# A change to a kernel

A Trainium2 kernel in raw Bass. Each change is traced through the code before it is run; then its result is given, and at the end why.

## The inputs

From the reference program:

~~~python
D_MODEL = 1024
BATCH = 1
SEQ = 2048
DEPTH = 1
MIX_WIDTH = D_MODEL
SSM_WIDTH = MIX_WIDTH // 2
CONV_WIDTH = MIX_WIDTH - SSM_WIDTH
SSM_GROUP = 16
SSM_N_GROUPS = SSM_WIDTH // SSM_GROUP
SSM_STATE = 64
CONV_HEAD_DIM = 64
CONV_N_HEADS = CONV_WIDTH // CONV_HEAD_DIM
CONV_K = 3
DT_MIN = 0.001
DT_MAX = 0.1
EPS = 1e-6
IN_COLS = 2 * SSM_WIDTH + 4 * CONV_WIDTH
GRID_W = 64
CTX_LEN = 256
D_MIX = D_MODEL
F_WIDTH = D_MIX // 4
N_FGROUPS = 4
FGROUP_DIM = F_WIDTH // N_FGROUPS
SSD_WIDTH = D_MIX - F_WIDTH
SSD_HEAD_DIM = 64
SSD_HEADS = SSD_WIDTH // SSD_HEAD_DIM
SSD_GROUPS = 4
HEADS_PER_GROUP = SSD_HEADS // SSD_GROUPS
D_STATE = 128
BC_WIDTH = SSD_GROUPS * D_STATE
CONV_DIM = SSD_WIDTH + 2 * BC_WIDTH
D_CONV = 7
CHUNK = 128
XBC_OFF = F_WIDTH + SSD_WIDTH
IN_WIDTH = XBC_OFF + CONV_DIM + 2 * SSD_HEADS
D_FF = -(-8 * D_MODEL // (3 * 256)) * 256
N_MOD = 6
_drawn_inputs = setup_inputs
def setup_inputs(seed=0):
    out = dict(first_inputs(seed))
    for name, value in second_inputs(seed + 1).items():
        if name != "x":
            out[name + "_2"] = value
    return out
def setup_inputs(seed=0):
    import zlib
    import numpy as np
    out = dict(_drawn_inputs(seed))
    spreads = {}
    factors = {'norm_gain': 2.893,
     'ssm_a_re': 64.0,
     'ssm_a_im': 41.312,
     'ssm_log_dt': 42.488,
     'ssm_b_re': 57.32,
     'ssm_b_im': 58.176,
     'ssm_c_re': 57.928,
     'ssm_c_im': 58.424,
     'ssm_d': 3.008,
     'b_glu': 187.088,
     'ctx_2': 43.432,
     'b_ada_2': 3.463,
     'conv_b_2': 8.0,
     'd_skip_2': 5.24,
     'c_ctx_2': 4.621}
    for name, (base, spread) in spreads.items():
        noise = np.random.default_rng([zlib.crc32(name.encode()), seed]).standard_normal(out[name].shape)
        drawn = base * np.exp(spread * noise) if base else spread * noise
        out[name] = __import__('jax').numpy.asarray(drawn.astype(out[name].dtype))
    for name, factor in factors.items():
        out[name] = (out[name] * factor).astype(out[name].dtype)
    return out
~~~

## The kernel

This version passes the check below. Parts that the changes do not touch are left out, as marked.

~~~python
from contextlib import ExitStack
import math
import numpy as np
import concourse.bass as bass
from concourse import mybir
F32 = mybir.dt.float32
F32R = mybir.dt.float32r
ALU = mybir.AluOpType
ACT = mybir.ActivationFunctionType
P = 128
D = 1024
KD = D // P
L = 2048
LC = 256
LT = L + LC
TILES = L // P
NB = 512
# ... lines 18 to 29 left out
FW = 256
FG = 64
SW = 768
HEADS, HD, SG, ST = 12, 64, 4, 128
HR = HEADS // SG
CONV_DIM = SW + 2 * SG * ST
XT_ = CONV_DIM // P
KC = 7
ROWLEN = 64
XBC = FW + SW
NCH = L // P
CCH = LC // P
FF = 2816
FT = FF // P
class Mem:
    def __init__(self, nc, stage):
        self.nc, self.stage, self.stack, self.sems = nc, stage, ExitStack(), []
    def sb(self, name, *shape):
        return self.stack.enter_context(self.nc.sbuf_tensor(f"{self.stage}_{name}", list(shape), F32))
    def sb_r(self, name, *shape):
        return self.stack.enter_context(self.nc.sbuf_tensor(f"{self.stage}_{name}", list(shape), F32R))
    def ps(self, name, *shape):
        return self.stack.enter_context(self.nc.psum_tensor(f"{self.stage}_{name}", list(shape), F32))
    def sem(self, name):
        self.sems.append(self.nc.alloc_semaphore(f"{self.stage}_{name}"))
        return self.sems[-1]
    def block(self):
        return self.stack.enter_context(self.nc.Block())
# ... lines 58 to 65 left out
def over(ap, shape):
    return ap.broadcast_to(list(shape))
def columns(vec, tiles):
    return vec.rearrange("(k p) -> p k", p=P)
def every_partition(vec, n=P):
    return vec.partition_broadcast(n)
def ahead(eng, n, prepare, finish):
    prepare(0, 0)
    with eng.Fori(0, n // 2 - 1) as i:
        for b in range(2):
            prepare(2 * i + b + 1, 1 - b)
            finish(2 * i + b, b)
    prepare(n - 1, 1)
    finish(n - 2, 0)
    finish(n - 1, 1)
def two_ahead(eng, n, first, second, finish, finish_first=False):
# ... lines 82 to 104 left out
        mm = nc.tensor.matmul(to, left[x], right[y], start=(first and p == 0), stop=(last and p == 2))
# ... lines 106 to 110 left out
        zeroed, made = m.sem("zeroed"), m.sem("made")
        block = m.block()
        @block.gpsimd
        def _(pool):
            nc.gpsimd.memset(ident[:, :], 0.0).then_inc(zeroed, 1)
            nc.gpsimd.memset(ones[:, :], 1.0).then_inc(made, 1)
            pool.wait_ge(zeroed, 1)
            nc.gpsimd.affine_select(out=ident[:, :], in_=ident[:, :], compare_op=ALU.not_equal, fill=1.0,
                                    base=0, pattern=[[-1, P]], channel_multiplier=1).then_inc(made, 1)
            pool.wait_ge(made, 2)
def norm_to_columns(nc, stage, src, tiles, hi, lo, col0, ident, gain, modulation=None):
# ... lines 122 to 132 left out
        ps = [m.ps(f"ps{i}", P, KD, P) for i in range(2)]
        vec = m.sem("vec")
        loaded = [m.sem(f"loaded{i}") for i in range(NX)]
        squared, rooted, inverted, scaled = m.sem("squared"), m.sem("rooted"), m.sem("inverted"), m.sem("scaled")
        turned, placed, shifted = m.sem("turned"), m.sem("placed"), m.sem("shifted")
        his, los = m.sem("his"), m.sem("los")
        ab, eps_set = m.sem("ab"), m.sem("eps_set")
        block = m.block()
        rows = src.rearrange("(t p) d -> t p d", p=P)
# ... lines 142 to 225 left out
        def _(pool):
            if modulation:
                pool.wait_ge(vec, 48)
                with pool.Fori(0, tiles // 2) as i:
                    for j in range(2):
                        t = 2 * i + j
                        pool.wait_ge(placed, t + 3)
                        nc.gpsimd.tensor_tensor(raw[:, j, :, :], raw[:, j, :, :], over(b[:, :, None], (P, KD, P)), ALU.add)\
                          .then_inc(shifted, 1)
        @block.tensor
        def _(pe):
            with pe.Fori(0, tiles // 2) as i:
                for j in range(2):
                    pe.wait_ge(scaled, 2 * i + j + 1)
                    pe.wait_ge(placed, 2 * i + j + 1)
                    for k in range(KD):
                        t = nc.tensor.transpose(ps[j][:, k, :], xn[:, j, k * P:(k + 1) * P], ident[:, :])
                    t.then_inc(turned, 1)
def short_convolution(nc, x_hi, x_lo, w_in, conv_w, out_t):
    with Mem(nc, "sc") as m:
# ... lines 246 to 249 left out
        hs = m.sb("hs", P, L)
        sz = m.sb("sz", P, 2, NB)
        y = m.sb("y", P, L)
        ps = [[m.ps(f"ps{i}{n}", P, NB) for n in range(LB)] for i in range(2)]
        taps_in, v_pad = m.sem("taps_in"), m.sem("v_pad")
        loaded = [m.sem(f"loaded{i}") for i in range(2)]
        (stored, free, his, los, proj, h_out, z_out, c_used, tap, b_used, half_z, z_used) = (m.sem(n) for n in (
            "stored", "free", "his", "los", "proj", "h_out", "z_out", "c_used", "tap", "b_used", "half_z", "z_used"))
        block = m.block()
        TILES_C = CW // P
        PARTS = 4
        H, C, B, Z = range(PARTS)
# ... lines 262 to 278 left out
        def _(sp):
            for k in range(3):
                sp.dma_start(taps[:, k, :], columns(conv_w[k, :], CW // P), allow_slow_non_contiguous=True)\
                  .then_inc(taps_in, 16)
            with sp.Fori(0, TILES_C) as j:
                for part in range(PARTS):
                    sp.wait_ge(los, PARTS * j + part + 1)
                    sp.dma_start(w[:, part % 2, :, :], wv[:, :, PART_AT[part], bass.ds(j * P, P)]).then_inc(loaded[part % 2], 16)
# ... lines 287 to 366 left out
        def _(pool):
            pool.sem_inc(free, 1)
            with pool.Fori(0, TILES_C) as j:
                pool.wait_ge(z_used, LB * j + 2 * LB)
                pool.dma_start(out_t[bass.ds(SSM_W // P + j, 1), :, :].rearrange("k p l -> p (k l)"), y[:, :]).then_inc(stored, 16)
                pool.wait_ge(stored, 16 * j + 16)
                pool.sem_inc(free, 1)
# ... lines 374 to 379 left out
        ps = [m.ps(f"ps{i}", P, NB) for i in range(2)]
        loaded = [m.sem(f"loaded{i}") for i in range(2)]
        stored, free = m.sem("stored"), m.sem("free")
        his, los, proj, gated, done = (m.sem(n) for n in ("his", "los", "proj", "gated", "done"))
        block = m.block()
        wv = w.rearrange("(k p) c -> p k c", p=P)
        @block.sync
        def _(sp):
            with sp.Fori(0, tiles // 2) as i:
                for b in range(2):
                    sp.wait_ge(los, 2 * i + b + 1)
                    sp.dma_start(wt[:, b, :, :], wv[:, :, bass.ds((2 * i + b) * P, P)]).then_inc(loaded[b], 16)
# ... lines 392 to 405 left out
        def _(act):
            nc.scalar.preload_act_table(ACT.Sigmoid)
            def prepare(e, b):
                act.wait_ge(loaded[b], 8 * (e - b) + 16)
                act.wait_ge(proj, (e + 1) * LB)
                nc.scalar.activation(w_hi[:, b, :, :], wt[:, b, :, :], ACT.Copy).then_inc(his, 1)
            def finish(e, b):
                for n in range(LB):
                    t = e * LB + n
                    act.wait_ge(proj, t + 2 * LB + 1)
                    act.wait_ge(done, t + 1)
                    nc.scalar.activation(sg[:, n % 2, :], ps[n % 2][:, :], ACT.Sigmoid).then_inc(gated, 1)
            ahead(act, tiles, prepare, finish)
# ... lines 419 to 422 left out
            def prepare(e, b):
                dve.wait_ge(his, e + 1)
                minus_hi(nc, w_lo[:, b, :, :], wt[:, b, :, :], w_hi[:, b, :, :]).then_inc(los, 1)
            def finish(e, b):
                dve.wait_ge(free, e + 1)
                for n in range(LB):
                    dve.wait_ge(gated, e * LB + n + 1)
                    nc.vector.tensor_tensor(y[:, b, n * NB:(n + 1) * NB], ps[n % 2][:, :], sg[:, n % 2, :], ALU.mult)\
                      .then_inc(done, 1)
# ... lines 432 to 466 left out
        pst = [m.ps(f"pst{i}", P, 4, P) for i in range(4)]
        psk = [m.ps(f"psk{i}", H1, 4, P) for i in range(4)]
        par, bld, cld, dld, chain_, act_done = (m.sem(n) for n in ("par", "bld", "cld", "dld", "chain", "act_done"))
        c_turned, w_turned, k_made, pe_free, w_ready, k_stored, t_loaded, k_pad = (
            m.sem(n) for n in ("c_turned", "w_turned", "k_made", "pe_free", "w_ready", "k_stored", "t_loaded", "k_pad"))
        uc_loaded = m.sem("uc_loaded")
        b_ready, q_ready, k_ready, for_act = (m.sem(n) for n in ("b_ready", "q_ready", "k_ready", "for_act"))
        block = m.block()
        (DT, X, MAG, TH, N, R, SIN, COS, DEN, QR, QI, T) = range(12)
# ... lines 476 to 504 left out
        def _(act):
            act.wait_ge(par, 96)
            nc.scalar.activation(sc[:, DT, :], dt[:, :], ACT.Exp).then_inc(act_done, 1)
            act.wait_ge(for_act, 1)
            nc.scalar.activation(sc[:, MAG, :], sc[:, X, :], ACT.Exp).then_inc(act_done, 1)
            act.wait_ge(for_act, 2)
            nc.scalar.activation(sc[:, SIN, :], sc[:, R, :], ACT.Sin).then_inc(act_done, 1)
            nc.scalar.activation(sc[:, COS, :], sc[:, N, :], ACT.Sin).then_inc(act_done, 1)
        @block.gpsimd
        def _(pool):
            nc.gpsimd.memset(kp[:, :, :], 0.0).then_inc(k_pad, 1)
# ... lines 516 to 518 left out
            def then(ins):
                n[0] += 1
                ins.then_inc(chain_, 1)
                dve.wait_ge(chain_, n[0])
# ... lines 523 to 663 left out
        ps = [m.ps(f"ps{i}", P, NB) for i in range(2)]
        pst = [m.ps(f"pst{i}", P, 4, P) for i in range(2)]
        w_in = [m.sem(f"w_in{i}") for i in range(WR)]
        stored = [m.sem(f"stored{i}") for i in range(2)]
        w_his, w_los, cut, cut_lo, proj, kept, turned, placed = (m.sem(n) for n in (
            "w_his", "w_los", "cut", "cut_lo", "proj", "kept", "turned", "placed"))
        block = m.block()
# ... lines 671 to 746 left out
        ps = [m.ps(f"ps{i}", P, 2, NC8) for i in range(4)]
# ... lines 748 to 751 left out
        made, kept = m.sem("made"), m.sem("kept")
# ... lines 753 to 762 left out
        loaded = [m.sem(f"loaded{i}") for i in range(2)]
        proj, copied, biased, stored = m.sem("proj"), m.sem("copied"), m.sem("biased"), m.sem("stored")
        block = m.block()
# ... lines 766 to 825 left out
        def _(pool):
            pool.wait_ge(gated, 1)
            nc.gpsimd.tensor_tensor(cc[:, :, :], cc[:, :, :], sg[:, :, :], ALU.mult).then_inc(ready, 1)
            recurrence(pool, nc.gpsimd, links[1], slice(QV, QP))
# ... lines 830 to 861 left out
        def _(dve):
            recurrence(dve, nc.vector, links[0], slice(0, QV))
            dve.wait_ge(b_in, 16)
            for part in range(4):
                cols = slice(part * (NM // 4), (part + 1) * (NM // 4))
                dve.wait_ge(copied, (part + 1) * (NM // NB // 4) + 2)
                nc.vector.tensor_tensor(row[:, cols], row[:, cols], bias[:, cols], ALU.add).then_inc(biased, 1)
# ... lines 869 to 871 left out
        ps = [m.ps(f"ps{i}", P, 4, P) for i in range(2)]
        pst = [m.ps(f"pst{i}", P, 4, P) for i in range(2)]
        made, kept, turned, placed = (m.sem(n) for n in ("made", "kept", "turned", "placed"))
        block = m.block()
# ... lines 876 to 914 left out
        def _(dve):
            for half in range(HALF):
                to = yt[:, :, half * P * T8:(half + 1) * P * T8].rearrange("p t (c j) -> p t j c", j=T8)
                for j in range(T8):
                    dve.wait_ge(turned, half * T8 + j + 1)
                    nc.vector.tensor_copy(to[:, :, j, :], pst[j % 2][:, :, :]).then_inc(placed, 1)
def s5_gate(nc, yt, w_glu, b_glu, silu_z, out_t):
    KS = SSM_W // P
# ... lines 923 to 928 left out
        ps = [m.ps(f"ps{i}", P, NB) for i in range(2)]
        loaded, biased = m.sem("loaded"), m.sem("biased")
        z_in = [m.sem(f"z_in{i}") for i in range(2)]
        stored = [m.sem(f"stored{i}") for i in range(2)]
        proj, gated, half_done, done = (m.sem(n) for n in ("proj", "gated", "half_done", "done"))
        block = m.block()
# ... lines 935 to 982 left out
def output_rows_1(nc, y_t, w_out, x, gain, x2):
    with Mem(nc, "or1") as m:
# ... lines 985 to 995 left out
        ps = [m.ps(f"ps{i}", P, D) for i in range(2)]
        g_in, eps_set = m.sem("g_in"), m.sem("eps_set")
# ... lines 998 to 1000 left out
        w_his, w_los, y_his, y_los, proj, added, squared, rooted, inverted, normed, stored, free = (
            m.sem(n) for n in ("w_his", "w_los", "y_his", "y_los", "proj", "added", "squared", "rooted", "inverted", "normed",
                               "stored", "free"))
        block = m.block()
# ... lines 1005 to 1049 left out
            def prepare(t, b):
                act.wait_ge(y_in[b], 8 * (t - b) + 16)
                act.wait_ge(proj, t + 1)
                nc.scalar.activation(y_hi[:, b, :, :], y[:, b, :, :], ACT.Copy).then_inc(y_his, 1)
            def finish(t, b):
                act.wait_ge(added, t + 3)
                nc.scalar.activation(junk[:, :], h[:, b, :], ACT.Square, accum_out=stat[:, b, 0:1]).then_inc(squared, 1)
                act.wait_ge(squared, t + 1)
                nc.scalar.activation(stat[:, b, 1:2], stat[:, b, 0:1], ACT.Sqrt, scale=1.0 / D, bias=eps[:, :])\
                  .then_inc(rooted, 1)
            ahead(act, TILES, prepare, finish)
        @block.vector
        def _(dve):
# ... lines 1063 to 1069 left out
            def prepare(t, b):
                dve.wait_ge(y_his, t + 1)
                nc.vector.tensor_tensor(y_lo[:, b, :, :], y[:, b, :, :], y_hi[:, b, :, :].bitcast(F32), ALU.subtract)\
                  .then_inc(y_los, 1)
# ... lines 1074 to 1094 left out
def convolved_projection(nc, h_hi, h_lo, w, conv_w, conv_b, xbc):
    with Mem(nc, "cp") as m:
# ... lines 1097 to 1100 left out
        rows, half = L // ROWLEN, KC // 2
# ... lines 1102 to 1107 left out
        ps = [m.ps(f"ps{n}", P, NB) for n in range(len(blocks))]
        taps_in, padded = m.sem("taps_in"), m.sem("padded")
        loaded, his, los = m.sem("loaded"), m.sem("his"), m.sem("los")
        proj, kept, tap, silu, stored, free = (m.sem(n) for n in ("proj", "kept", "tap", "silu", "stored", "free"))
        block = m.block()
# ... lines 1113 to 1115 left out
        def _(sp):
            sp.dma_start(taps[:, :, :], conv_w.rearrange("(t p) k -> p t k", p=P)).then_inc(taps_in, 16)
            sp.dma_start(bias[:, :], columns(conv_b, XT_), allow_slow_non_contiguous=True).then_inc(taps_in, 16)
            with sp.Fori(0, XT_) as t:
                sp.wait_ge(los, t + 1)
                sp.dma_start(wt[:, :, :], wv[:, :, bass.ds(t * P, P)]).then_inc(loaded, 16)
# ... lines 1122 to 1134 left out
        def _(act):
# ... lines 1136 to 1139 left out
            def prepare(t, b):
                act.wait_ge(loaded, 16 * t + 16)
                act.wait_ge(proj, (t + 1) * NBL)
                nc.scalar.activation(w_hi[:, b, :, :], wt[:, :, :], ACT.Copy).then_inc(his, 1)
            def finish(t, b):
                act.wait_ge(silu, t + 1)
                for n, (at, size) in enumerate(blocks):
                    act.wait_ge(proj, t * NBL + n + 2 * NBL + 1)
                    if n < LB:
                        r = NB // ROWLEN
                        to = pad[:, b, n * r * pitch:(n + 1) * r * pitch].rearrange("p (r c) -> p r c", c=pitch)
# ... lines 1151 to 1158 left out
        def _(dve):
# ... lines 1160 to 1163 left out
            def prepare(t, b):
                dve.wait_ge(his, t + 1)
                minus_hi(nc, w_lo[:, b, :, :], wt[:, :, :], w_hi[:, b, :, :]).then_inc(los, 1)
# ... lines 1167 to 1192 left out
def decays(nc, h_hi, h_lo, w_dt, dt_bias, a_log, decay_rows, totals, decay_cols, ident, ones):
# ... lines 1194 to 1197 left out
    with Mem(nc, "dec") as m:
# ... lines 1199 to 1204 left out
        rows = m.sb("rows", P, len(groups), P)
        cols = m.sb("cols", P, CH, 3, 64)
        ps = m.ps("ps", P, CH, H2)
# ... lines 1208 to 1211 left out
        pst = m.ps("pst", P, len(groups), P)
        raw_made, raw_kept = m.sem("raw_made"), m.sem("raw_kept")
        blocks = [(n * NB, NB) for n in range(LB)] + [(L, LC)]
        filled, loaded, w_split, proj, for_act, link, exped, ready, summed, turned, stored = (
            m.sem(n) for n in ("filled", "loaded", "w_split", "proj", "for_act", "link", "exped", "ready", "summed", "turned",
                               "stored"))
        block = m.block()
# ... lines 1219 to 1234 left out
        def _(pool):
            nc.gpsimd.memset(tri[:, :, :], 1.0).then_inc(filled, 1)
            nc.gpsimd.memset(cols[:, :, :, :], 0.0).then_inc(filled, 1)
            pool.wait_ge(filled, 2)
            for i, (sign, base) in enumerate(((1, 0), (-1, 0), (-1, -1), (1, -1))):
                nc.gpsimd.affine_select(out=tri[:, i, :], in_=tri[:, i, :], compare_op=ALU.is_ge, fill=0.0, base=base,
                                        pattern=[[sign, P]], channel_multiplier=-sign).then_inc(filled, 1)
        @block.tensor
        def _(pe):
# ... lines 1244 to 1257 left out
            for to, of in ((psa, 0), (psx, 2)):
                for d in range(2):
                    hs = slice(d * HEADS, (d + 1) * HEADS)
# ... lines 1261 to 1267 left out
        def _(act):
            act.wait_ge(loaded, 48)
            nc.scalar.activation(al[:, :], al[:, :], ACT.Exp).then_inc(exped, 1)
            for n, (at, size) in enumerate(blocks):
                act.wait_ge(raw_made, n + 1)
                nc.scalar.activation(raw[:, at:at + size], psr[n % 2][:, 0:size], ACT.Copy).then_inc(raw_kept, 1)
# ... lines 1274 to 1279 left out
        def _(dve):
            n = [0]
            def then(ins):
                n[0] += 1
                ins.then_inc(link, 1)
                dve.wait_ge(link, n[0])
# ... lines 1286 to 1317 left out
            for d in range(2):
                hs, to = slice(d * HEADS, (d + 1) * HEADS), slice(32 * d, 32 * d + HEADS)
                then(nc.vector.tensor_copy(cols[:, :, 0, to], dt_[:, :, hs]))
                then(nc.vector.tensor_copy(cols[:, :, 1, to], a[:, :, hs]))
            dve.wait_ge(turned, 1)
# ... lines 1323 to 1326 left out
            for d in range(2):
                hs, to = slice(d * HEADS, (d + 1) * HEADS), slice(32 * d, 32 * d + HEADS)
                then(nc.vector.tensor_tensor(cols[:, :, 2, to], x[:, :, hs], dt_[:, :, hs], ALU.mult))
            dve.sem_inc(ready, 1)
def turn_chunk(nc, xc, pst, tiles, ident):
    for k in range(tiles):
        t = nc.tensor.transpose(pst[:, k, :], xc[:, k, :], ident[:, :])
    return t
def chunk_states(nc, rows, xw, pss):
    XR = SW // P
    for g in range(SG):
        mm = nc.tensor.matmul(pss[:, g // 2, (g % 2) * HR * HD:(g % 2 + 1) * HR * HD], rows[:, XR + g, :],
                              xw[:, g * HR:(g + 1) * HR, :].rearrange("p h d -> p (h d)"), start=True, stop=True)
# ... lines 1340 to 1408 stand in the diff
        xc = m.sb("xc", P, 2, TS, P)
        dc = m.sb("dc", P, 2, 3 * 64)
        dec = m.sb("dec", P, LT // P, 2 * HEADS)
        rows = m.sb("rows", P, 2, TS, P)
        xw = m.sb("xw", P, 2, HEADS, HD)
        h = m.sb("h", P, 2, HEADS, HD)
        pst = [m.ps(f"pst{i}", P, 12, P) for i in range(2)]
        pss = m.ps("pss", P, 2, NB)
        start, turned, kept, weighted, made, decayed, ahead_s, stored, free, begun = (
            m.sem(n) for n in ("start", "turned", "kept", "weighted", "made", "decayed", "ahead", "stored", "free", "begun"))
        loaded = [m.sem(f"loaded{i}") for i in range(2)]
        block = m.block()
        @block.sync
        def _(sp):
            sp.dma_start(dec[:, :, :].rearrange("p c h -> p (c h)"), every_partition(totals.rearrange("c h -> (c h)")))\
# ... lines 1424 to 1426 left out
            with sp.Fori(0, NCH // 2) as i:
                sp.reg_sub(chunk, chunk, 2)
                last = sp.snap(chunk, min_val=1, max_val=NCH - 1)
                for b in range(2):
                    t = 2 * i + b
                    sp.wait_ge(turned, t + 1)
                    sp.wait_ge(weighted, t + 1)
                    c = last - b
                    sp.dma_start(xc[:, b, :, :], xbc[0:TS, :, bass.ds(c * P, P)].rearrange("k p l -> p k l")).then_inc(loaded[b], 16)
                    sp.dma_start(dc[:, b, :], decay_cols[bass.ds(c, 1), :, :].rearrange("c p x -> p (c x)")).then_inc(loaded[b], 16)
        @block.tensor
        def _(pe):
            pe.sem_inc(turned, 2)
            pe.sem_inc(made, 2)
            def turn(t, b):
                pe.wait_ge(loaded[b], 16 * (t - b) + 32)
                pe.wait_ge(kept, t + 1)
                turn_chunk(nc, xc[:, b, :, :], pst[b], TS, ident).then_inc(turned, 1)
            def states(t, b):
                pe.wait_ge(weighted, t + 3)
                pe.wait_ge(ahead_s, t + 1)
                chunk_states(nc, rows[:, b, :, :], xw[:, b, :, :], pss).then_inc(made, 1)
            ahead(pe, NCH, turn, states)
        @block.scalar
        def _(act):
            act.sem_inc(kept, 2)
            with act.Fori(0, NCH // 2) as i:
                for b in range(2):
                    t = 2 * i + b
                    act.wait_ge(turned, t + 3)
                    act.wait_ge(made, t + 1)
                    nc.scalar.activation(rows[:, b, :, :], pst[b][:, 0:TS, :], ACT.Copy).then_inc(kept, 1)
        @block.vector
        def _(dve):
            dve.sem_inc(weighted, 2)
            dve.sem_inc(ahead_s, 1)
            dve.wait_ge(start, 16)
            nc.vector.tensor_copy(h[:, 0, :, :], hb[:, :, :]).then_inc(begun, 1)
            dve.wait_ge(begun, 1)
            def weigh(t, b):
                dve.wait_ge(kept, t + 3)
                nc.vector.tensor_tensor(xw[:, b, :, :], rows[:, b, 0:XR, :].rearrange("p k (h d) -> p (k h) d", d=HD),
                                        over(dc[:, b, 128 + 32:128 + 32 + HEADS, None], (P, HEADS, HD)), ALU.mult)\
                  .then_inc(weighted, 1)
            def advance(t, b, c):
                dve.wait_ge(free, t + 1)
                nc.vector.tensor_tensor(h[:, 1 - b, :, :], h[:, b, :, :],
                                        over(dec[:, bass.ds(c, 1), HEADS:2 * HEADS].rearrange("p c h -> p (c h)")[:, :, None],
                                             (P, HEADS, HD)), ALU.mult).then_inc(decayed, 1)
# ... lines 1476 to 1508 left out
def ssd_outputs(nc, xbc, silu_z, decay_rows, totals, decay_cols, d_skip, hf, hb_in, y_t, ident, ones):
    XR = SW // P
    TS = XR + SG
    H2 = 2 * HEADS
    IN = 4
    with Mem(nc, "so") as m:
        xc = m.sb("xc", P, IN, XT_, P)
        dc = m.sb("dc", P, IN, 3 * 64)
        decay = m.sb("decay", P, 2, H2, P)
        z = m.sb("z", P, IN, XR, P)
        hb = m.sb("hb", P, IN, HEADS, HD)
        h = m.sb("h", P, 2, HEADS, HD)
        dec = m.sb("dec", P, LT // P, H2)
# ... lines 1522 to 1526 left out
        rows = m.sb("rows", P, 2, TS, P)
        xw = m.sb("xw", P, 2, HEADS, HD)
        xd = m.sb("xd", P, 2, 2, HEADS, HD)
        y = m.sb("y", P, 2, XR, P)
        pst = m.ps("pst", P, 12, P)
        psc = m.ps("psc", P, SG, P)
        psy = m.ps("psy", P, 8, P)
        pss = m.ps("pss", P, 2, NB)
        start, masks, begun = m.sem("start"), m.sem("masks"), m.sem("begun")
        loaded = [m.sem(f"loaded{i}") for i in range(IN)]
        decay_in = [m.sem(f"decay_in{i}") for i in range(2)]
        stored = [m.sem(f"stored{i}") for i in range(2)]
# ... lines 1539 to 1544 left out
        block = m.block()
# ... lines 1546 to 1592 left out
        def _(pe):
            def prepare(c, s, i):
# ... lines 1595 to 1602 left out
            def finish(c, s, i):
# ... lines 1604 to 1613 left out
                for hh in range(HEADS):
                    if hh == 2 * BANK:
                        pe.wait_ge(skipped, c + 1)
                    to = psy[HD * (hh % 2):HD * (hh % 2) + HD, hh // 2, :]
# ... lines 1618 to 1626 left out
        def _(act):
# ... lines 1628 to 1631 left out
            def prepare(c, s, i):
# ... lines 1633 to 1652 left out
        def _(dve):
# ... lines 1654 to 1664 left out
            def prepare(c, s, i):
# ... lines 1666 to 1709 left out
        def _(pool):
# ... lines 1711 to 1717 left out
            def prepare(c, s, i):
# ... lines 1719 to 1732 left out
def fourier_tables():
    B, A8 = L // P, 8
# ... lines 1735 to 1740 left out
    over_c = np.stack([np.concatenate([c, -s], 1), np.concatenate([s, c], 1)], 1)
    k = (B * np.arange(P)[None, :] + np.arange(B)[:, None]).reshape(-1)
    ka = (np.arange(P)[:, None] * k[None, :] % L) * (2 * np.pi / L)
    over_a = np.stack([np.cos(ka), np.sin(ka)], 1)
    return [np.ascontiguousarray(t, np.float32) for t in (over_b, over_c, over_a)]
def fourier_over_b(nc, h_hi, h_lo, w_u, over_b, g_out):
    B, A8 = L // P, 8
    NA = P // A8
    FT2 = FW // P
    with Mem(nc, "fb") as m:
# ... lines 1751 to 1758 left out
        w_in, tb_in, w_split, cut, cut_lo, proj, kept_u, made_g, kept_g, stored, free = (m.sem(n) for n in (
            "w_in", "tb_in", "w_split", "cut", "cut_lo", "proj", "kept_u", "made_g", "kept_g", "stored", "free"))
        block = m.block()
# ... lines 1762 to 1764 left out
        def _(sp):
            sp.dma_start(w[:, :, :], w_u.rearrange("(k p) c -> p k c", p=P)).then_inc(w_in, 16)
            sp.dma_start(tb[:, :], over_b.rearrange("p r c -> p (r c)")).then_inc(tb_in, 16)
        @block.scalar
        def _(act):
            act.sem_inc(cut, 2)
            act.wait_ge(w_in, 16)
            nc.scalar.activation(w_hi[:, :, :], w[:, :, :], ACT.Copy).then_inc(w_split, 1)
# ... lines 1773 to 1779 left out
        def _(dve):
# ... lines 1781 to 1784 left out
            def cut_low(t, b):
                dve.wait_ge(proj, t + 1)
                nc.vector.tensor_copy(s_lo[:, b, :, :].rearrange("p k (b a) -> p k b a", b=B), slab_of(h_lo, t)).then_inc(cut_lo, 1)
# ... lines 1788 to 1816 left out
        def _(pe):
# ... lines 1818 to 1821 left out
            def prepare(t, b):
                pe.wait_ge(cut, t + 3)
                pe.wait_ge(cut_lo, t + 1)
                pe.wait_ge(kept_u, t + 1)
                for k in range(KD):
                    mm = three_products(nc, psu[b][:, :], (s_hi[:, b, k, :], s_lo[:, b, k, :]), (w_hi[:, k, :], w_lo[:, k, :]),
                                        k == 0, k == KD - 1)
                mm.then_inc(proj, 1)
            def finish(t, b):
                pe.wait_ge(kept_u, t + 3)
                pe.wait_ge(kept_g, t + 1)
                for x in range(FT2):
# ... lines 1834 to 1909 stand in the diff
    with Mem(nc, "or2") as m:
        w = m.sb("w", P, WR, D)
        w_hi, w_lo = m.sb_r("w_hi", P, KD, D), m.sb_r("w_lo", P, KD, D)
        gs = m.sb("gs", P, KS)
        gg = m.sb("gg", P, 2, D)
        y = m.sb("y", P, 2, KD, P)
        y_hi, y_lo = m.sb_r("y_hi", P, 2, KD, P), m.sb_r("y_lo", P, 2, KD, P)
        sq = m.sb("sq", P, 2, KS, P)
        ry = m.sb("ry", P, 2, 2, P)
        xr = m.sb("xr", P, 2, D)
# ... lines 1920 to 1923 left out
        ps = [m.ps(f"ps{i}", P, D) for i in range(2)]
# ... lines 1925 to 1933 left out
        block = m.block()
# ... lines 1935 to 1937 left out
        def _(sp):
            def load(t, b):
                sp.wait_ge(y_los, t + 1)
                sp.dma_start(y[:, b, :, :], y_t[:, :, bass.ds(t * P, P)].rearrange("k p l -> p k l")).then_inc(y_in[b], 16)
# ... lines 1942 to 1944 left out
            sp.dma_start(gs[:, :], columns(g_ssd, KS), allow_slow_non_contiguous=True).then_inc(vec_in, 16)
# ... lines 1946 to 1952 left out
            sp.dma_start(gg[:, 0, :], every_partition(g_post)).then_inc(vec_in, 16)
            sp.dma_start(gg[:, 1, :], every_partition(gate)).then_inc(vec_in, 16)
# ... lines 1955 to 1960 left out
        def _(pe):
            pe.sem_inc(proj, 2)
            def first(t, b):
# ... lines 1964 to 1980 left out
        def _(act):
# ... lines 1982 to 1989 left out
            def first(t, b):
# ... lines 1991 to 1999 left out
            def finish(t, b):
                act.wait_ge(proj, t + 3)
                nc.scalar.activation(junk[:, :], ps[b][:, :], ACT.Square, accum_out=stat[:, b, 0:1]).then_inc(squared, 1)
                act.wait_ge(squared, t + 1)
                nc.scalar.activation(stat[:, b, 1:2], stat[:, b, 0:1], ACT.Sqrt, scale=1.0 / D, bias=eps[:, :]).then_inc(rooted, 1)
            two_ahead(act, TILES, first, second, finish)
        @block.vector
        def _(dve):
# ... lines 2008 to 2024 left out
            def prepare(t, b):
# ... lines 2026 to 2054 left out
def feed_forward(nc, x3, g_pre, shift, scale, w_gate, w_up, w_down, g_post, gate, out, ident):
# ... lines 2056 to 2059 left out
    with Mem(nc, "ff") as m:
# ... lines 2061 to 2081 left out
        loaded = [m.sem(f"loaded{i}") for i in range(2)]
        d_in = [m.sem(f"d_in{i}") for i in range(PIECES)]
        xt_in = [m.sem(f"xt_in{i}") for i in range(2)]
        (w_hi, w_lo, proj, gated, made, p_hi, p_lo, used, kept, squared, summed, rooted, inv, normed, added, stored) = (
            m.sem(n) for n in ("w_hi", "w_lo", "proj", "gated", "made", "p_hi", "p_lo", "used", "kept", "squared", "summed",
                               "rooted", "inv", "normed", "added", "stored"))
# ... lines 2088 to 2091 left out
        block = m.block()
# ... lines 2093 to 2196 left out
        def _(act):
# ... lines 2198 to 2220 left out
            def body(n, last):
# ... lines 2222 to 2236 left out
                for j in range(NF):
# ... lines 2238 to 2246 left out
                    if j % FT == FT - 1:
# ... lines 2248 to 2252 left out
                        for r in range(RT):
                            to = nc.scalar.activation(h[:, r, cols], psd[r][:, :], ACT.Copy)
# ... lines 2255 to 2351 left out
        def _(pool):
# ... lines 2353 to 2369 left out
            def body(n, last):
# ... lines 2371 to 2375 left out
                for r in range(RT):
# ... lines 2377 to 2380 left out
                    nc.gpsimd.tensor_tensor(h[:, r, :], h[:, r, :], xr[:, r % 2, :], ALU.add).then_inc(added, 1)
# ... lines 2382 to 2391 left out
def program(nc, d):
    with Mem(nc, "all") as m:
        ident, ones = m.sb("ident", P, P), m.sb("ones", P, P)
        make_constants(nc, ident, ones)
        w_in = d["w_in"][0]
        with Mem(nc, "m1") as m1:
# ... lines 2398 to 2412 left out
            yt = m1.sb("yt", P, SSM_W // P, L)
            s5_outputs(nc, uc, st, q, toeplitz, yt, ident)
            s5_gate(nc, yt, d["w_glu"][0], d["b_glu"][0], d["s_z1"], d["s_y1"])
        output_rows_1(nc, d["s_y1"], d["w_out"][0], d["x"][0], d["final_norm_gain"], d["s_x2"])
        w_in2 = d["w_in_2"][0]
        mod, modc = (lambda i: d["s_mod"][0, i * D:(i + 1) * D]), (lambda i: d["s_mod"][1, i * D:(i + 1) * D])
        with Mem(nc, "m3") as m3:
            h_hi, h_lo = m3.sb_r("h_hi", P, KD, LT), m3.sb_r("h_lo", P, KD, LT)
            gain = d["g_pre_mix_2"][0]
            norm_to_columns(nc, "nc", d["ctx_2"][0], LC // P, h_hi, h_lo, L, ident, gain, (modc(0), modc(1)))
            norm_to_columns(nc, "n2", d["s_x2"], TILES, h_hi, h_lo, 0, ident, gain, (mod(0), mod(1)))
            silu_projection(nc, "z2", h_hi, h_lo, w_in2[:, FW:XBC], SW // P, d["s_z2"])
            convolved_projection(nc, h_hi, h_lo, w_in2[:, XBC:XBC + CONV_DIM], d["conv_w_2"][0], d["conv_b_2"][0], d["s_xbc"])
# ... lines 2426 to 2435 stand in the diff
        output_rows_2(nc, d["s_y2"], d["w_out_2"][0], d["g_ssd_2"][0], d["g_post_mix_2"][0], mod(2), d["s_x2"], d["s_x3"], ones)
        feed_forward(nc, d["s_x3"], d["g_pre_ffn_2"][0], mod(3), mod(4), d["w_gate_2"][0], d["w_up_2"][0], d["w_down_2"][0],
                     d["g_post_ffn_2"][0], mod(5), d["out"][0], ident)
SCRATCH = {
    "s_mod": (2, 6 * D),
    "s_uc": (HALF, P, G1, P), "s_z1": (SSM_W // P, P, L), "s_y1": (KD, P, L), "s_kernels": (H1, G1, 7 * H1 + P), "s_x2": (L, D),
    "s_g": (P // 8, P, FW // P * 2 * P), "s_z2": (SW // P, P, L), "s_xbc": (XT_, P, LT), "s_decay_rows": (LT // P, 2 * HEADS, P), "s_totals": (LT // P, 2 * HEADS),
    "s_decay_cols": (LT // P, P, 3 * 64), "s_hb": (NCH, P, HEADS * HD), "s_y2": (KD, P, L), "s_x3": (L, D),
}
_INS = ["x", "norm_gain", "w_in", "ssm_a_re", "ssm_a_im", "ssm_log_dt", "ssm_b_re", "ssm_b_im", "ssm_c_re", "ssm_c_im",
# ... lines 2446 to 2464 left out
~~~

## The check

Each version is built for the chip and then run in the instruction-level simulator with its race detector on. The run must end, and the outputs must be finite and agree with the reference within bounds. A version can fail by a data race, a semaphore race, a deadlock, NaN or inf, wrong values, a read of memory that it has not written, or a refusal by the build. The simulator fills memory that was never written with NaN and refuses most reads of bytes that still belong to an earlier tile. The race detector takes semaphore waits and drains, with what follows from them, as order. Queue order serves between TensorE's matmuls and transposes, except in the row-tile case below; on another engine it does not order a compute instruction's write after an earlier compute instruction's read, whatever the distance. It also counts as data races, when nothing orders them, two engines on one PSUM bank and 32-partition quadrant, reads included; two matmuls from different row tiles of one tiling mode into one bank and quadrant; and two Pool instructions in which different Q7 cores both read or both write the same 16 partitions, the cores being counted from each operand's start partition. A wait on an engine's compute instruction covers its earlier compute instructions. Most reads of SBUF or PSUM bytes last written under another tensor's name are refused, padding included.

## Change 1, to the kernel above

~~~diff
--- before.py
+++ after.py
@@ -1340,69 +1340,67 @@
     return mm
 def states_view(h):
     return h.rearrange("p (b x) d -> p b (x d)", b=2)
-def context_states(nc, xbc, totals, decay_cols, hf, hb, ident):
+def context_states(nc, m, block, xbc, totals, decay_cols, hf, hb, ident):
     XR, TS = SW // P, SW // P + SG
-    with Mem(nc, "cst") as m:
-        xc = m.sb("xc", P, CCH, TS, P)
-        dc = m.sb("dc", P, CCH, 3, 64)
-        dec = m.sb("dec", P, LT // P, 2 * HEADS)
-        rows = m.sb("rows", P, TS, P)
-        xw = m.sb("xw", P, HEADS, HD)
-        pst = m.ps("pst", P, 12, P)
-        pss = m.ps("pss", P, 2, NB)
-        loaded, turned, kept, weighted, made, link = (m.sem(n) for n in ("loaded", "turned", "kept", "weighted", "made", "link"))
-        block = m.block()
-        work = [(0, 0, hf, True), (0, 1, hb, True), (1, 0, hf, False), (1, 1, hb, False)]
-        @block.sync
-        def _(sp):
-            for c in range(CCH):
-                sp.dma_start(xc[:, c, :, :], xbc[0:TS, :, L + c * P:L + (c + 1) * P].rearrange("k p l -> p k l")).then_inc(loaded, 16)
-                sp.dma_start(dc[:, c, :, :].rearrange("p a b -> p (a b)"), decay_cols[NCH + c, :, :]).then_inc(loaded, 16)
-            sp.dma_start(dec[:, :, :].rearrange("p c h -> p (c h)"), every_partition(totals.rearrange("c h -> (c h)")))\
-              .then_inc(loaded, 16)
-        @block.tensor
-        def _(pe):
-            pe.wait_ge(loaded, 80)
-            for c in range(CCH):
-                if c:
-                    pe.wait_ge(kept, c)
-                turn_chunk(nc, xc[:, c, :, :], pst, TS, ident).then_inc(turned, 1)
-                for x in range(2):
-                    pe.wait_ge(weighted, 2 * c + x + 1)
-                    chunk_states(nc, rows, xw, pss).then_inc(made, 1)
-        @block.scalar
-        def _(act):
-            for c in range(CCH):
-                act.wait_ge(turned, c + 1)
-                if c:
-                    act.wait_ge(made, 2 * c)
-                nc.scalar.activation(rows[:, :, :], pst[:, 0:TS, :], ACT.Copy).then_inc(kept, 1)
-        @block.vector
-        def _(dve):
-            n = [0]
-            def then(ins):
-                n[0] += 1
-                ins.then_inc(link, 1)
-                dve.wait_ge(link, n[0])
-            dve.wait_ge(loaded, 80)
-            for w, (c, x, h, first) in enumerate(work):
-                dve.wait_ge(kept, c + 1)
-                if w:
-                    dve.wait_ge(made, w)
-                nc.vector.tensor_tensor(xw[:, :, :], rows[:, 0:XR, :].rearrange("p k (h d) -> p (k h) d", d=HD),
-                                        over(dc[:, c, 2, 32 * x:32 * x + HEADS, None], (P, HEADS, HD)), ALU.mult).then_inc(weighted, 1)
-                dve.wait_ge(made, w + 1)
-                sts = pss[:, :, 0:2 * HR * HD]
-                if first:
-                    then(nc.vector.tensor_copy(states_view(h), sts))
-                elif x == 0:
-                    then(nc.vector.tensor_tensor(h, h, over(dec[:, NCH + 1, 0:HEADS, None], (P, HEADS, HD)), ALU.mult))
-                    then(nc.vector.tensor_tensor(states_view(h), states_view(h), sts, ALU.add))
-                else:
-                    t = xw[:, :, :]
-                    then(nc.vector.tensor_copy(states_view(t), sts))
-                    then(nc.vector.tensor_tensor(t, t, over(dec[:, NCH, HEADS:2 * HEADS, None], (P, HEADS, HD)), ALU.mult))
-                    then(nc.vector.tensor_tensor(h, h, t, ALU.add))
+    xc = m.sb("c_xc", P, CCH, TS, P)
+    dc = m.sb("c_dc", P, CCH, 3, 64)
+    dec = m.sb("c_dec", P, LT // P, 2 * HEADS)
+    rows = m.sb("c_rows", P, TS, P)
+    xw = m.sb("c_xw", P, HEADS, HD)
+    pst = m.ps("c_pst", P, 12, P)
+    pss = m.ps("c_pss", P, 2, NB)
+    loaded, turned, kept, weighted, made, link = (m.sem(n) for n in ("c_loaded", "c_turned", "c_kept", "c_weighted", "c_made", "c_link"))
+    work = [(0, 0, hf, True), (0, 1, hb, True), (1, 0, hf, False), (1, 1, hb, False)]
+    @block.sync
+    def _(sp):
+        for c in range(CCH):
+            sp.dma_start(xc[:, c, :, :], xbc[0:TS, :, L + c * P:L + (c + 1) * P].rearrange("k p l -> p k l")).then_inc(loaded, 16)
+            sp.dma_start(dc[:, c, :, :].rearrange("p a b -> p (a b)"), decay_cols[NCH + c, :, :]).then_inc(loaded, 16)
+        sp.dma_start(dec[:, :, :].rearrange("p c h -> p (c h)"), every_partition(totals.rearrange("c h -> (c h)")))\
+          .then_inc(loaded, 16)
+    @block.tensor
+    def _(pe):
+        pe.wait_ge(loaded, 80)
+        for c in range(CCH):
+            if c:
+                pe.wait_ge(kept, c)
+            turn_chunk(nc, xc[:, c, :, :], pst, TS, ident).then_inc(turned, 1)
+            for x in range(2):
+                pe.wait_ge(weighted, 2 * c + x + 1)
+                chunk_states(nc, rows, xw, pss).then_inc(made, 1)
+    @block.scalar
+    def _(act):
+        for c in range(CCH):
+            act.wait_ge(turned, c + 1)
+            if c:
+                act.wait_ge(made, 2 * c)
+            nc.scalar.activation(rows[:, :, :], pst[:, 0:TS, :], ACT.Copy).then_inc(kept, 1)
+    @block.vector
+    def _(dve):
+        n = [0]
+        def then(ins):
+            n[0] += 1
+            ins.then_inc(link, 1)
+            dve.wait_ge(link, n[0])
+        dve.wait_ge(loaded, 80)
+        for w, (c, x, h, first) in enumerate(work):
+            dve.wait_ge(kept, c + 1)
+            if w:
+                dve.wait_ge(made, w)
+            nc.vector.tensor_tensor(xw[:, :, :], rows[:, 0:XR, :].rearrange("p k (h d) -> p (k h) d", d=HD),
+                                    over(dc[:, c, 2, 32 * x:32 * x + HEADS, None], (P, HEADS, HD)), ALU.mult).then_inc(weighted, 1)
+            dve.wait_ge(made, w + 1)
+            sts = pss[:, :, 0:2 * HR * HD]
+            if first:
+                then(nc.vector.tensor_copy(states_view(h), sts))
+            elif x == 0:
+                then(nc.vector.tensor_tensor(h, h, over(dec[:, NCH + 1, 0:HEADS, None], (P, HEADS, HD)), ALU.mult))
+                then(nc.vector.tensor_tensor(states_view(h), states_view(h), sts, ALU.add))
+            else:
+                t = xw[:, :, :]
+                then(nc.vector.tensor_copy(states_view(t), sts))
+                then(nc.vector.tensor_tensor(t, t, over(dec[:, NCH, HEADS:2 * HEADS, None], (P, HEADS, HD)), ALU.mult))
+                then(nc.vector.tensor_tensor(h, h, t, ALU.add))
 def backward_states(nc, xbc, totals, decay_cols, hb, hb_in, ident):
     XR, TS = SW // P, SW // P + SG
     with Mem(nc, "bst") as m:
@@ -1834,76 +1832,74 @@
                     mm = nc.tensor.matmul(psg[b][:, x, :], u[:, b, x * P:(x + 1) * P], tb[:, :], start=True, stop=True)
                 mm.then_inc(made_g, 1)
             ahead(pe, NA, prepare, finish)
-def fourier_rest(nc, g_in, over_c, over_a, y_t):
+def fourier_rest(nc, m, block, g_in, over_c, over_a, y_t):
     B, A8 = L // P, 8
     NA = P // A8
     FT2 = FW // P
     SCALE = 1.0 / math.sqrt(L * FG)
-    with Mem(nc, "fr") as m:
-        tc = m.sb("tc", P, 2, 2 * P)
-        ta = m.sb("ta", P, 2, L)
-        g = m.sb("g", P, NA, FT2 * 2, B, A8)
-        gs = m.sb("gs", P, 2, FT2 * 2, P)
-        hs = m.sb("hs", P, 2, FT2, 2, P)
-        y = m.sb("y", P, FT2, L)
-        psh = [m.ps(f"psh{i}", P, FT2, 2 * P) for i in range(2)]
-        psy = [m.ps(f"psy{i}", P, FT2, P) for i in range(2)]
-        (loaded, g_loaded, cut_g, made_h, kept_h, made_y, kept_y, stored) = (m.sem(n) for n in (
-            "loaded", "g_loaded", "cut_g", "made_h", "kept_h", "made_y", "kept_y", "stored"))
-        block = m.block()
-        @block.sync
-        def _(sp):
-            for t in range(0, NA, 4):
-                sp.dma_start(g[:, t:t + 4, :, :, :].rearrange("p t x k a -> p t (x k a)"), g_in[t:t + 4, :, :].rearrange("t p x -> p t x"))\
-                  .then_inc(g_loaded, 16)
-            sp.dma_start(tc[:, :, :], over_c).then_inc(loaded, 16)
-            sp.dma_start(ta[:, :, :], over_a).then_inc(loaded, 16)
-            sp.wait_ge(kept_y, B + 2)
-            for k in range(FT2):
-                sp.dma_start(y_t[k, :, :], y[:, k, :]).then_inc(stored, 16)
-            sp.wait_ge(stored, 16 * FT2)
-        @block.scalar
-        def _(act):
-            act.wait_ge(g_loaded, NA // 4 * 16)
-            with act.Fori(0, B // 2) as i:
-                for b in range(2):
-                    t = 2 * i + b
-                    act.wait_ge(made_h, t + 1)
-                    nc.scalar.activation(gs[:, b, :, :].rearrange("p x (t a) -> p x t a", a=A8),
-                                         g[:, :, :, bass.ds(t, 1), :].rearrange("p t x k a -> p x t (k a)"), ACT.Copy).then_inc(cut_g, 1)
-        @block.vector
-        def _(dve):
-            dve.sem_inc(kept_h, 2)
-            dve.sem_inc(kept_y, 2)
-            dve.sem_inc(made_y, 1)
-            def prepare(t, b):
-                dve.wait_ge(made_h, t + 3)
-                nc.vector.tensor_copy(hs[:, b, :, :, :].rearrange("p t r c -> p t (r c)"), psh[b][:, :, :]).then_inc(kept_h, 1)
-            def finish(t, b):
-                dve.wait_ge(made_y, t + 2)
-                to = y[:, :, :].rearrange("p t (k1 k2) -> p t k1 k2", k2=B)[:, :, :, bass.ds(t, 1)].rearrange("p t a b -> p t (a b)")
-                nc.vector.tensor_scalar(to, psy[b][:, :, :], SCALE, None, ALU.mult).then_inc(kept_y, 1)
-            ahead(dve, B, prepare, finish)
-        @block.tensor
-        def _(pe):
-            pe.sem_inc(made_h, 2)
-            pe.wait_ge(loaded, 32)
-            def prepare(t, b):
-                pe.wait_ge(cut_g, t + 1)
-                pe.wait_ge(kept_h, t + 1)
-                for x in range(FT2):
-                    for ri in range(2):
-                        mm = nc.tensor.matmul(psh[b][:, x, :], gs[:, b, 2 * x + ri, :], tc[:, ri, :], start=(ri == 0), stop=(ri == 1))
-                mm.then_inc(made_h, 1)
-            def finish(t, b):
-                pe.wait_ge(kept_h, t + 3)
-                pe.wait_ge(kept_y, t + 1)
-                for x in range(FT2):
-                    for ri in range(2):
-                        mm = nc.tensor.matmul(psy[b][:, x, :], hs[:, b, x, ri, :], ta[:, ri, bass.ds(t * P, P)],
-                                              start=(ri == 0), stop=(ri == 1))
-                mm.then_inc(made_y, 1)
-            ahead(pe, B, prepare, finish)
+    tc = m.sb("tc", P, 2, 2 * P)
+    ta = m.sb("ta", P, 2, L)
+    g = m.sb("g", P, NA, FT2 * 2, B, A8)
+    gs = m.sb("gs", P, 2, FT2 * 2, P)
+    hs = m.sb("hs", P, 2, FT2, 2, P)
+    y = m.sb("y", P, FT2, L)
+    psh = [m.ps(f"psh{i}", P, FT2, 2 * P) for i in range(2)]
+    psy = m.ps("psy", P, 2, FT2, P)
+    (loaded, g_loaded, cut_g, made_h, kept_h, made_y, kept_y, stored) = (m.sem(n) for n in (
+        "loaded", "g_loaded", "cut_g", "made_h", "kept_h", "made_y", "kept_y", "stored"))
+    @block.sync
+    def _(sp):
+        for t in range(0, NA, 4):
+            sp.dma_start(g[:, t:t + 4, :, :, :].rearrange("p t x k a -> p t (x k a)"), g_in[t:t + 4, :, :].rearrange("t p x -> p t x"))\
+              .then_inc(g_loaded, 16)
+        sp.dma_start(tc[:, :, :], over_c).then_inc(loaded, 16)
+        sp.dma_start(ta[:, :, :], over_a).then_inc(loaded, 16)
+        sp.wait_ge(kept_y, B + 2)
+        for k in range(FT2):
+            sp.dma_start(y_t[k, :, :], y[:, k, :]).then_inc(stored, 16)
+        sp.wait_ge(stored, 16 * FT2)
+    @block.scalar
+    def _(act):
+        act.wait_ge(g_loaded, NA // 4 * 16)
+        with act.Fori(0, B // 2) as i:
+            for b in range(2):
+                t = 2 * i + b
+                act.wait_ge(made_h, t + 1)
+                nc.scalar.activation(gs[:, b, :, :].rearrange("p x (t a) -> p x t a", a=A8),
+                                     g[:, :, :, bass.ds(t, 1), :].rearrange("p t x k a -> p x t (k a)"), ACT.Copy).then_inc(cut_g, 1)
+    @block.vector
+    def _(dve):
+        dve.sem_inc(kept_h, 2)
+        dve.sem_inc(kept_y, 2)
+        dve.sem_inc(made_y, 1)
+        def prepare(t, b):
+            dve.wait_ge(made_h, t + 3)
+            nc.vector.tensor_copy(hs[:, b, :, :, :].rearrange("p t r c -> p t (r c)"), psh[b][:, :, :]).then_inc(kept_h, 1)
+        def finish(t, b):
+            dve.wait_ge(made_y, t + 2)
+            to = y[:, :, :].rearrange("p t (k1 k2) -> p t k1 k2", k2=B)[:, :, :, bass.ds(t, 1)].rearrange("p t a b -> p t (a b)")
+            nc.vector.tensor_scalar(to, psy[:, b, :, :], SCALE, None, ALU.mult).then_inc(kept_y, 1)
+        ahead(dve, B, prepare, finish)
+    @block.tensor
+    def _(pe):
+        pe.sem_inc(made_h, 2)
+        pe.wait_ge(loaded, 32)
+        def prepare(t, b):
+            pe.wait_ge(cut_g, t + 1)
+            pe.wait_ge(kept_h, t + 1)
+            for x in range(FT2):
+                for ri in range(2):
+                    mm = nc.tensor.matmul(psh[b][:, x, :], gs[:, b, 2 * x + ri, :], tc[:, ri, :], start=(ri == 0), stop=(ri == 1))
+            mm.then_inc(made_h, 1)
+        def finish(t, b):
+            pe.wait_ge(kept_h, t + 3)
+            pe.wait_ge(kept_y, t + 1)
+            for x in range(FT2):
+                for ri in range(2):
+                    mm = nc.tensor.matmul(psy[:, b, x, :], hs[:, b, x, ri, :], ta[:, ri, bass.ds(t * P, P)],
+                                          start=(ri == 0), stop=(ri == 1))
+            mm.then_inc(made_y, 1)
+        ahead(pe, B, prepare, finish)
 def output_rows_2(nc, y_t, w_out, g_ssd, g_post, gate, x2, x3, ones):
     KF = FW // P
     KS = SW // P
@@ -2426,10 +2422,12 @@
             decays(nc, h_hi, h_lo, w_in2[:, XBC + CONV_DIM:], d["dt_bias_2"][0], d["a_log_2"][0], d["s_decay_rows"],
                    d["s_totals"], d["s_decay_cols"], ident, ones)
             fourier_over_b(nc, h_hi, h_lo, w_in2[:, 0:FW], d["t_over_b"], d["s_g"])
-        fourier_rest(nc, d["s_g"], d["t_over_c"], d["t_over_a"], d["s_y2"])
         with Mem(nc, "m4") as m4:
             hf, hb = m4.sb("hf", P, HEADS, HD), m4.sb("hb", P, HEADS, HD)
-            context_states(nc, d["s_xbc"], d["s_totals"], d["s_decay_cols"], hf[:, :, :], hb[:, :, :], ident)
+            with Mem(nc, "cf") as m5:
+                block = m5.block()
+                context_states(nc, m5, block, d["s_xbc"], d["s_totals"], d["s_decay_cols"], hf[:, :, :], hb[:, :, :], ident)
+                fourier_rest(nc, m5, block, d["s_g"], d["t_over_c"], d["t_over_a"], d["s_y2"])
             backward_states(nc, d["s_xbc"], d["s_totals"], d["s_decay_cols"], hb, d["s_hb"], ident)
             ssd_outputs(nc, d["s_xbc"], d["s_z2"], d["s_decay_rows"], d["s_totals"], d["s_decay_cols"], d["d_skip_2"][0],
                         hf, d["s_hb"], d["s_y2"], ident, ones)
~~~

### Trace

1. Hunks in order.
   - Hunk 1: `context_states` loses its own `Mem` and block and takes `m, block`. Its tensors and semaphores gain the prefix `c_`; its instructions keep their shapes and waits.
   - Hunk 2: `fourier_rest` likewise takes `m, block`. The two tensors `psy0`, `psy1` of `P, FT2, P` become one `psy = m.ps("psy", P, 2, FT2, P)`. The DVE read becomes `psy[:, b, :, :]` and the PE write `psy[:, b, x, :]`.
   - Hunk 3: `program` opens `Mem(nc, "cf")`, makes one block, and calls `context_states` and then `fourier_rest` into it, inside `m4`. The earlier call of `fourier_rest` goes.

2. Space. PSUM per partition: `c_pst` 12·128·4 = 6144 B, `c_pss` 2·512·4 = 4096 B, `psh0` and `psh1` 2·256·4 = 2048 B each, `psy` 2·2·128·4 = 2048 B. The sum is 16384 B, exactly the 16 KiB that exists, or 3+2+2+1 = 8 banks. With `psy0` and `psy1` padded to a bank each it would have been nine, which explains the merge. SBUF: the context part is 10240+1536+1728+5120+3072 = 21696 B; the Fourier part is 2048+16384+32768+4096+4096+16384 = 75776 B. With `hf`, `hb` and the constants this comes to about 105 KB, far below 208 KiB. Space closes.

3. Names: `cf_c_loaded` against `cf_loaded`, `cf_c_rows` and so on are all distinct. The SBUF tensor `c_dec` is filled by its DMA before `dve.wait_ge(loaded, 80)` passes (5 DMAs × 16 = 80). `hf` and `hb` are written whole by the `first` copies. Is `s_g` complete before the move? It is written in `fourier_over_b`, whose block ends earlier in both versions. These accesses have writers under their own names.

4. Two functions per engine on one block: `@block.sync`, `@block.tensor`, `@block.scalar` and `@block.vector` are each used twice. How the builder treats a second one is not printed; appending to the engine's stream in call order is the plain reading, and the rest is traced with that.

5. Deadlock from concatenation? SP: five context loads with no wait, then the `g` loads (NA = 16, so four DMAs, 64), `tc`, `ta`, then `sp.wait_ge(kept_y, B + 2)`. The context part on PE, ACT and DVE waits only on context semaphores, so each engine leaves it: `kept` reaches 2, `weighted` 4, `made` 4. Then the Fourier presets run: `kept_h` 2, `kept_y` 2, `made_y` 1 on DVE, `made_h` 2 on PE. ACT's `g_loaded` wait of 64 is met. No cycle appears.

6. Context and Fourier overlapping. PE may already be in Fourier `prepare(0)` while DVE reads `c_pss` for w = 3. Those are different banks: `psh` has its own, and every tensor here is a whole number of banks. ACT's last `c_pst` read is ordered before PE's last context products by `kept`, then `weighted`. Nothing collides between the two halves.

7. Now `psy` alone. The tensor is 512 fp32 per partition, one whole bank; b = 0 is bytes 0–1023 and b = 1 bytes 1024–2047. PE writes all 128 partitions (four quadrants), and DVE reads all 128. The check counts two engines on one bank and quadrant as a data race, reads included. The Trainium skill's PSUM page says the same of the chip: disjoint columns of the same bank × quadrant still collide. The question is therefore whether PE `finish(t)` can run while DVE `finish(t-1)` reads the other half.

8. Orders under `ahead` with n = B = 16. PE: prep0, prep1, fin0, prep2, fin1, prep3, fin2, … DVE has the same sequence. Take t = 1.
   - PE fin1 waits `kept_h >= 4`: the preset 2 plus DVE prep0 and prep1. It waits `kept_y >= 2`: the preset alone meets this.
   - DVE fin0 waits `made_y >= 2`: the preset 1 plus PE fin0. It follows DVE prep1 in the queue.
   - So DVE prep1 precedes both, and PE fin0 precedes both. Nothing yet orders fin1 against DVE fin0.

9. Could prep2 on PE, standing between fin0 and fin1, carry the missing order? It waits `cut_g >= 3` and `kept_h >= 3`. `kept_h` 3 is DVE prep0. `cut_g` 3 is ACT trip 2, which waited `made_h >= 3`, the preset 2 plus PE prep0. Neither involves DVE fin0. ACT may already be far enough ahead that prep2 goes straight through.

10. Middle trip, t = 8 (b = 0): PE fin8 waits `kept_h >= 11` (DVE prep8, the ninth) and `kept_y >= 9` (2 + 7, so DVE fin0 to fin6). DVE fin7 comes after DVE prep8 and is not covered. It reads `psy[:, 1, :, :]` while PE writes `psy[:, 0, x, :]`. Last trip, t = 15: `kept_y >= 16` covers fin0 to fin13; DVE fin14 is open. For every t from 1 to 15 the pair is unordered. The `kept_y, t + 1` slack is a two-buffer count: it protects the same half's bytes, which is right for data but not for the bank.

11. In the other direction, DVE fin(t-1) has no wait on PE fin(t), only on fin(t-1) through `made_y >= t + 1`. The pair therefore lacks an edge both ways. In the old code `psy[0]` and `psy[1]` were separate tensors, so the same slack met different banks if each tensor held its own.

12. The accumulation bits of the shared bank: each group is ri = 0 with start and ri = 1 immediately after, groups never interleaving on PE. A `start=True` on one half clears only bits, and the other half's sums are already complete. The values would be right but for the collision.

13. `psh[b]` keeps a whole bank per buffer; PE prep(t) waits `kept_h >= t + 1`, which is DVE prep(t-2), the last reader of that bank. That one closes. `y` and `hs` are unchanged, and the store waits `kept_y >= 18`, all 16 copies.

14. Weighing: the only fault found is the unordered PE write and DVE read in the one bank of `psy`, first met at PE fin1 against DVE fin0. The missing edge is there on every schedule, so a detector that works by order should report it. Lesser doubt lies in the double use of each block engine, which the printed lines do not settle. The forecast is a PSUM bank race.

Verdict before the run: it fails with a data race (chance of passing: 4 in 100).

### Result

The version failed with a data race.

~~~text
PsumBankConflict: PSUM bank conflict (core 0): DVE READ(cf_psy) and the earlier PE WRITE(cf_psy) both use PSUM bank 7, partitions 0-31, and nothing orders them: the earlier instruction is PE instruction #6864 and engine DVE is only synchronized with PE instructions through #6859.
Prior Instruction I-7822 :  PE Matmult out=[dt.float32@cf_psy_set+256:[[512, 128], [1, 128]]] in=[dt.float32@cf_ta_set:R[PE_tmp_7820][[4096, 128], [1, 128]], dt.float32@cf_hs_set+512:[[1024, 128], [1, 128]]] start_tensor_calc=True stop_tensor_calc=False tile_size=(128, 128) tile_position=(0, 0) 
Current Instruction I-7736 : DVE TensorScalarPtr out=[dt.float32@cf_y_set:R[DVE_tmp_7734][[4096, 128], [16, 256]]] in=[dt.float32@cf_psy_set:[[512, 128], [1, 256]], 0.002762135864009951] op0=AluOpType.mult reverse0=False op1=AluOpType.bypass reverse1=False apply_transpose=False is_tensor_scalar_addr=False is_scalar_tensor_tensor=False is_tensor_tensor_scan=False negate_second_output=False  update:S[cf_kept_y]++1
Prior Instruction Traceback:
  File
~~~

## Trying a fix

Step 10 found this fault. The message shows its first instance: PE #6864 writes `cf_psy_set+256`, half 1, in finish 1; the DVE reads half 0 in finish 0. Both use bank 7, and DVE is synchronized with PE only through #6859.

~~~diff
--- before.py
+++ after.py
@@ -1894,5 +1894,5 @@
         def finish(t, b):
             pe.wait_ge(kept_h, t + 3)
-            pe.wait_ge(kept_y, t + 1)
+            pe.wait_ge(kept_y, t + 2)
             for x in range(FT2):
                 for ri in range(2):
~~~

The preset of 2 plus t copies makes `t + 2`, so PE finish t follows DVE finish t-1, the last reader of bank 7. DVE finish t-1 needs only PE finish t-1 and products through prepare t, all earlier in PE's queue, so no cycle arises; finish 0 passes on the preset. PSUM stays at eight banks. The remaining risk is a second fault in the merged block that this one hid, which seems small. Chance of passing: 93 in 100.

The patched version passed the check.

The run confirms that one more copy in PE's `kept_y` wait orders each write after the read of the other half; the merged block and the eight banks stand, not run on a chip. The patch cures the fault. It gives up the overlap of PE `finish(t)` with DVE `finish(t-1)`, which the shared bank forbids. Splitting `psy` again would need a ninth bank, unless room is made elsewhere.

## Why change 1 failed

Two engines may not be in one PSUM bank and 32-partition quadrant without an order between them, reads included; disjoint columns do not help. The rule is in the message, the check and the Trainium skill's PSUM page. Before the change, the same waits stood over `psy0` and `psy1`, evidently in separate banks. A chip would be harmed if the two accesses overlap; not run.

The trace in hindsight. Step 8 decided it by finding PE fin1 and DVE fin0 unordered. Step 9 closed the last path, through `prepare(2)`, step 7 supplied the bank rule, and step 10 gave the count that the patch raises by one. One clause of step 6 is false: PE cannot run the matmuls of `prepare(0)` while DVE reads `c_pss` for w = 3, because they wait for `kept_h`, whose preset DVE raises only after its context part; the step's conclusion stands. Step 4 assumed that a second function on one block engine is appended; the build accepted it, the failing run reached the Fourier matmuls, and the patched version passes with it. Step 2's 16384 bytes also hold in the patched version, which keeps the merged `psy`.

To carry over. When two PSUM buffers that different engines use in turn are merged into one bank to save space, recheck the waits by bank and quadrant. A two-buffer slack that protects each half's bytes does not by itself order one engine's access to one half with another engine's access to the other.
